# A change to a kernel

A Trainium2 kernel in Tile. Each change is traced through the code before it is run; then its result is given, and at the end why.

## The inputs

From the reference program:

~~~python
D_MODEL = 1024
BATCH = 1
SEQ = 256
DEPTH = 2
N_MIXERS = 2
N_EVEN = (DEPTH + 1) // 2
N_ODD = DEPTH // 2
ALPHA = (2.0 * DEPTH) ** 0.25
BETA_INIT = (8.0 * DEPTH) ** -0.25
LN_EPS = 1e-5
GDN_K_HEADS = 4
GDN_V_HEADS = 8
GDN_HEAD_K = 128
GDN_HEAD_V = 128
GDN_KDIM = GDN_K_HEADS * GDN_HEAD_K
GDN_VDIM = GDN_V_HEADS * GDN_HEAD_V
GDN_CONV = 4
GDN_CHUNK = 64
GDN_QKV = 2 * GDN_KDIM + GDN_VDIM
GDN_IN = GDN_QKV + GDN_VDIM + 2 * GDN_V_HEADS
GDN_EPS = 1e-6
SWA_Q_HEADS = 16
SWA_KV_HEADS = 2
SWA_GROUP = SWA_Q_HEADS // SWA_KV_HEADS
SWA_HEAD_DIM = 64
SWA_WINDOW = 128
SWA_BLOCK = 128
SWA_QDIM = SWA_Q_HEADS * SWA_HEAD_DIM
SWA_KVDIM = SWA_KV_HEADS * SWA_HEAD_DIM
SWA_IN = SWA_QDIM + 2 * SWA_KVDIM
REL_BUCKETS = 32
REL_MAX_DIST = 128
FFN_DIM = 2816
N_EXPERTS = 8
TOP_K = 2
EXPERT_DIM = 3584
kernel_name = 'hybrid_gdn_swa_moe_deepnorm'
~~~

The reference program's inputs, by name, type and shape:

~~~text
x: float32 [1, 256, 1024]
a_w_in: float32 [1, 1024, 3088]
a_conv_w: float32 [1, 4, 2048]
a_a_log: float32 [1, 8]
a_dt_bias: float32 [1, 8]
a_norm_w: float32 [1, 128]
a_w_out: float32 [1, 1024, 1024]
b_w_in: float32 [1, 1024, 1280]
b_b_in: float32 [1, 1280]
b_sinks: float32 [1, 16]
b_w_out: float32 [1, 1024, 1024]
rel_bias: float32 [32, 16]
ffn_w_gate: float32 [1, 1024, 2816]
ffn_w_up: float32 [1, 1024, 2816]
ffn_w_down: float32 [1, 2816, 1024]
moe_router: float32 [1, 1024, 8]
moe_w_gate: float32 [1, 8, 1024, 3584]
moe_w_up: float32 [1, 8, 1024, 3584]
moe_w_down: float32 [1, 8, 3584, 1024]
ln_g: float32 [2, 2, 1024]
ln_b: float32 [2, 2, 1024]
~~~

## The kernel

This version passes the check below. Parts that the changes do not touch are left out, as marked.

~~~python
import math
from contextlib import ExitStack
from itertools import chain, cycle
import concourse.bass as bass
import concourse.tile as tile
from concourse import mybir
from concourse._compat import with_exitstack
import concourse._compat as _compat
def _warn_once_fixed(msg, *args, **kwargs):
    pass
_compat.warn_once_per_call_stack = _warn_once_fixed
try:
    _compat.log.warn_once_per_call_stack = _warn_once_fixed
    bass.log.warn_once_per_call_stack = _warn_once_fixed
except Exception:
    pass
F32 = mybir.dt.float32
F32R = mybir.dt.float32r
I32 = mybir.dt.int32
AF = mybir.ActivationFunctionType
OP = mybir.AluOpType
AX = mybir.AxisListType
P = 128
D = 1024
T = 256
KC = D // P
ALPHA = 4.0 ** 0.25
LN_EPS = 1e-5
GDN_EPS = 1e-6
FFN = 2816
E = 8
NE = 8
EF = 3584
NEG = -1e30
LAG = 1
FN = (6, 6, 2)
ZN = (1, 2)
HS = P * (P + 1)
C_ID, C_TRIU, C_TRIS, C_IOTA, C_J, C_MB, C_OH = 0, 128, 256, 384, 512, 640, 768
# ... lines 40 to 46 stand in the diff
    c = np.zeros((P, C_W + D), np.float32)
    i = np.arange(P)
    c[:, C_ID:C_ID + P] = np.eye(P)
    c[:, C_TRIU:C_TRIU + P] = i[:, None] <= i[None, :]
    c[:, C_TRIS:C_TRIS + P] = i[:, None] < i[None, :]
    c[:, C_IOTA:C_IOTA + P] = i[None, :]
    c[:, C_J:C_J + P] = np.eye(P)[:, ::-1]
    for n, b in enumerate((16, 32)):
        top = i[(i // b) % 2 == 0]
        c[:, C_MB + 64 * n:C_MB + 64 * (n + 1)] = i[:, None] // b == top[None, :] // b + 1
    c[:, C_EX:C_EX + E] = P * np.arange(E)[None, :]
    c[:, C_SP:C_SP + 2] = SPARE + i[:, None] + P * np.arange(2)[None, :]
    df = np.maximum(i, 1).astype(np.float32)
    large = 16 + (np.log(df / np.float32(16)) / np.float32(math.log(8.0)) * np.float32(16)).astype(np.int32)
    bucket = np.where(i < 16, i, np.minimum(large, 31))
    c[:32, C_OH:C_OH + P] = bucket[None, :] == np.arange(32)[:, None]
    return c
@with_exitstack
def kernel_body(ctx: ExitStack, tc: tile.TileContext, A, out):
    nc = tc.nc
    V, S, G, PE = nc.vector, nc.scalar, nc.gpsimd, nc.tensor
    small = ctx.enter_context(tc.tile_pool(name="small", bufs=2))
    small.tile([P, PAD], F32, name="pad", bufs=1)
    per = ctx.enter_context(tc.tile_pool(name="per", bufs=1))
    ps_pool = ctx.enter_context(tc.tile_pool(name="ps", bufs=1, space=bass.MemoryType.PSUM))
    ps_bufs = {"mm": 2, "tr": 2, "acc": 4}
    dram = ctx.enter_context(tc.tile_pool(name="dram", bufs=1, space=bass.MemoryType.DRAM))
    ring_a = ctx.enter_context(tc.tile_pool(name="ring_a", bufs=3))
    split = ctx.enter_context(tc.tile_pool(name="split", bufs=4))
    ident = per.tile([P, P], F32, name="ident")
    cst = per.tile([P, C_EX - P], F32, name="cst")
    def cs(c, n=P):
        return cst[:, c - P:c - P + n]
    triu, tris, iota, flip = cs(C_TRIU), cs(C_TRIS), cs(C_IOTA), cs(C_J)
    def bank(tag):
        return ps_pool.tile([P, 512], F32, name=tag, tag=tag, bufs=ps_bufs[tag])
    def mm(n=512):
        return bank("mm")[:, :n]
    def trb():
        return bank("tr")
    def accb():
        return bank("acc")
    def raw_in(pool, tag, **kw):
        return lambda: pool.tile([P, 2048], F32, name="raw", tag=tag, **kw)
    base = [raw_in(ring_a, "raw")] * 3
    raws = [cycle(base)]
    def more_ring(c, name, bufs, keep=()):
        pool = c.enter_context(tc.tile_pool(name=name, bufs=bufs))
        turns = base + [raw_in(pool, "raw")] * bufs + list(keep)
        def go():
            while True:
                turns.append(turns.pop(0))
                yield turns[-1]
        raws[0] = go()
        return turns
    quanta = [4]
    behind = [None]
    turn = [None]
    subs = []
    def unit(src, a, b, pieces=1):
        raw = next(raws[0])()
        n = a * b
        for c in range(pieces):
            w = slice(c * b // pieces, (c + 1) * b // pieces)
            nc.sync.dma_start(raw[:, :n].rearrange("p (a b) -> p a b", a=a)[:, :, w], src[:, :, w])
        hi = split.tile([P, 2048], F32R, name="hi", tag="hi")
        lo = split.tile([P, 2048], F32R, name="lo", tag="lo")
        nq = quanta[0]
        with ExitStack() as late:
            if behind[0] is not None:
                late.enter_context(tc.issue_after(behind[0].ins))
            for q in range(nq):
                c = slice(q * n // nq, (q + 1) * n // nq)
                S.copy(hi[:, c], raw[:, c])
                subs.append(V.tensor_sub(lo[:, c], raw[:, c], hi[:, c].bitcast(F32)))
        return (hi[:, :n].rearrange("p (a b) -> p a b", a=a), lo[:, :n].rearrange("p (a b) -> p a b", a=a))
    def colunits(w, c0, n):
        v = w.rearrange("(k p) n -> p k n", p=P)
        if n == 512:
            return [unit(v[:, 0:4, c0:c0 + n], 4, n), unit(v[:, 4:8, c0:c0 + n], 4, n)]
        return [unit(v[:, :, c0:c0 + n], 8, n)]
    def up(n=512):
        return accb()[:, :n]
    def mm3(ps, xh, xl, whs, first, last):
        n = len(whs)
        for k, (wh, _) in enumerate(whs):
            PE.matmul(ps, xh(k), wh, start=first and k == 0, stop=False)
            PE.matmul(ps, xl(k), wh, start=False, stop=False)
        for k, (_, wl) in enumerate(whs):
            PE.matmul(ps, xh(k), wl, start=False, stop=last and k == n - 1)
    def mm3_steps(ps, xh, xl, whs, first, last):
        n = len(whs)
        for k, (wh, _) in enumerate(whs):
            PE.matmul(ps, xh(k), wh, start=first and k == 0, stop=False)
            PE.matmul(ps, xl(k), wh, start=False, stop=False)
            yield
        for k, (_, wl) in enumerate(whs):
            turn[0] = PE.matmul(ps, xh(k), wl, start=False, stop=last and k == n - 1)
            if k % 2:
                yield
    def lin_steps(xT, us, ps, n, tb):
        per_u = KC // len(us)
        for u, (wh, wl) in enumerate(us):
            yield from mm3_steps(ps, lambda k: xT[0][:, u * per_u + k, tb * P:(tb + 1) * P],
                                 lambda k: xT[1][:, u * per_u + k, tb * P:(tb + 1) * P],
                                 [(wh[:, k, :], wl[:, k, :]) for k in range(per_u)],
                                 u == 0, u == len(us) - 1)
    def rows_steps(xT, us, ps, tb, u0, nu):
        for u, (wh, wl) in enumerate(us):
            for h in range(2):
                yield from mm3_steps(ps[h], lambda k: xT[0][:, 2 * (u0 + u) + k, tb * P:(tb + 1) * P],
                                     lambda k: xT[1][:, 2 * (u0 + u) + k, tb * P:(tb + 1) * P],
                                     [(wh[:, k, h * 512:(h + 1) * 512], wl[:, k, h * 512:(h + 1) * 512]) for k in range(2)],
                                     u0 + u == 0, u0 + u == nu - 1)
    def take(steps, n):
        for _ in range(n):
            if next(steps, 0) == 0:
                return
    def lin(xT, blocks, us, ps, order):
        for bi, tb in order:
            w, c0, n, bk = blocks[bi]
            if bi not in us:
                us[bi] = colunits(w, c0, n)
            if (bi, tb) not in ps:
                ps[bi, tb] = bk(n)
            per_u = KC // len(us[bi])
            for u, (wh, wl) in enumerate(us[bi]):
                mm3(ps[bi, tb], lambda k: xT[0][:, u * per_u + k, tb * P:(tb + 1) * P],
                    lambda k: xT[1][:, u * per_u + k, tb * P:(tb + 1) * P],
                    [(wh[:, k, :], wl[:, k, :]) for k in range(per_u)],
                    u == 0, u == len(us[bi]) - 1)
    def linear(xT, w, c0, n, bank=mm):
        us = colunits(w, c0, n)
        ps = [bank(n) for _ in range(2)]
        per_u = KC // len(us)
        for u, (wh, wl) in enumerate(us):
            for tb in range(2):
                mm3(ps[tb], lambda k: xT[0][:, u * per_u + k, tb * P:(tb + 1) * P],
                    lambda k: xT[1][:, u * per_u + k, tb * P:(tb + 1) * P],
                    [(wh[:, k, :], wl[:, k, :]) for k in range(per_u)],
                    u == 0, u == len(us) - 1)
        return ps
    def linear_rows(xT, w, nfc, done, tail, ahead=()):
        v = w.rearrange("(f p) n -> p f n", p=P)
        nu = nfc // 2
        ps = [[accb(), accb()] for _ in range(2)]
        def part(u, wts, tb):
            wh, wl = wts
            for h in range(2):
                mm3(ps[tb][h], lambda k: xT[0][:, 2 * u + k, tb * P:(tb + 1) * P],
                    lambda k: xT[1][:, 2 * u + k, tb * P:(tb + 1) * P],
                    [(wh[:, k, h * 512:(h + 1) * 512], wl[:, k, h * 512:(h + 1) * 512]) for k in range(2)],
                    u == 0, u == nu - 1)
        for u in range(nu - tail):
            wts = unit(v[:, 2 * u:2 * u + 2, :], 2, D)
            for tb in range(2):
                part(u, wts, tb)
        last = [unit(v[:, 2 * u:2 * u + 2, :], 2, D) for u in range(nu - tail, nu)]
        for tb in range(2):
            for n, wts in enumerate(last):
# ... lines 207 to 209 left out
            behind[0] = done(tb, ps[tb])
        ahead[1]()
    def split4(src, dst, tb, g):
        p = trb()
        for c in range(4):
            PE.transpose(p[:, c * P:(c + 1) * P], src[:, c * P:(c + 1) * P], ident)
        pv = p.rearrange("p (c t) -> p c t", c=4)
        hi = dst[0][:, 4 * g:4 * g + 4, tb * P:(tb + 1) * P]
        S.copy(hi, pv)
        V.tensor_sub(dst[1][:, 4 * g:4 * g + 4, tb * P:(tb + 1) * P], pv, hi.bitcast(F32))
    def splitT(src, dst, tb):
        for g in range(2):
            split4(src[:, 512 * g:512 * (g + 1)], dst, tb, g)
    def new_xT(name, t):
        return tuple(per.tile([P, KC, T], F32R, name=name + n, tag=t + n) for n in "hl")
    def rsqrt(out, a, shape):
        t = small.tile(shape, F32, name="rs_t", tag="rs_t%d" % len(shape))
        hx = small.tile(shape, F32, name="rs_h", tag="rs_h%d" % len(shape))
        V.tensor_scalar(t.bitcast(I32), a.bitcast(I32), 1, None, op0=OP.logical_shift_right)
        V.tensor_scalar(hx, a, -0.5, None, op0=OP.mult)
        V.tensor_scalar(out.bitcast(I32), t.bitcast(I32), -1, 0x5f3759df, op0=OP.mult, op1=OP.add)
        for _ in range(3):
            if shape == [P, 1]:
                V.scalar_tensor_tensor(t, out, hx, out, op0=OP.mult, op1=OP.mult)
# ... lines 234 to 236 left out
            V.scalar_tensor_tensor(out, t, 1.5, out, op0=OP.add, op1=OP.mult)
    x = [per.tile([P, D], F32, name="x%d" % tb) for tb in range(2)]
    def ln_params(n, queue=None):
        i, j = divmod(n, 2)
        gb = per.tile([P, 2, D], F32, name="lngb", tag="lngb")
        g, b = gb[:, 0], gb[:, 1]
        for t, w in ((g, "ln_g"), (b, "ln_b")):
            (queue or nc.sync).dma_start(t, A[w][i, j:j + 1, :].to_broadcast([P, D]))
        return g, b
    def layer_norm(xt, g, b):
# ... lines 247 to 253 left out
        V.tensor_scalar(ve, mv[:, 1:2], LN_EPS, None, op0=OP.add)
        rsqrt(rs, ve, [P, 1])
        for c in range(2):
            s = slice(c * 512, (c + 1) * 512)
            V.scalar_tensor_tensor(xt[:, s], xt[:, s], mv[:, 0:1], g[:, s], op0=OP.subtract, op1=OP.mult)
            last = V.scalar_tensor_tensor(xt[:, s], xt[:, s], rs, b[:, s], op0=OP.mult, op1=OP.add)
        return last
    def norm(lnp, name):
        def done(tb, ps):
            for h in range(2):
                s = slice(h * 512, (h + 1) * 512)
                V.scalar_tensor_tensor(x[tb][:, s], x[tb][:, s], ALPHA, ps[h], op0=OP.mult, op1=OP.add)
            last = layer_norm(x[tb], *lnp)
            return last
        return done
    def norm_and_split(lnp, dst, name):
        def done(tb, ps):
            last = norm(lnp, name)(tb, ps)
            splitT(x[tb], dst, tb)
            return last
        return done
    nc.scalar.dma_start(ident, A["consts"][:, 0:P])
    for tb in range(2):
        for h in range(2):
            nc.sync.dma_start(x[tb][:, h * 512:(h + 1) * 512], A["x"][0, tb * P:(tb + 1) * P, h * 512:(h + 1) * 512])
    gctx = ctx.enter_context(ExitStack())
    xT = new_xT("x0T", "A")
    for tb in range(2):
        splitT(x[tb], xT, tb)
    gp = gctx.enter_context(tc.tile_pool(name="gdn", bufs=1))
    tokp = gctx.enter_context(tc.tile_pool(name="tok", bufs=3))
    w_in = A["a_w_in"][0]
    def project(c0):
        ps = linear(xT, w_in, c0, 512)
        tk = tokp.tile([P, 2, 512], F32, name="tk", tag="tk", bufs=1)
        for tb in range(2):
            S.copy(tk[:, tb, :], ps[tb])
# ... lines 291 to 306 left out
    for tb in range(2):
# ... lines 308 to 321 left out
    for tb in range(2):
# ... lines 323 to 340 left out
    G.tensor_scalar(m0, t0, 0.0, None, op0=OP.max)
    G.tensor_scalar(y0, m0, -2.0, None, op0=OP.mult)
    G.tensor_tensor(y0, y0, t0, op=OP.add)
    S.activation(y0, y0, AF.Exp)
    G.tensor_scalar(beta, ba[:, :, 0, :], -85.0, None, op0=OP.max)
    S.activation(beta, beta, AF.Exp, scale=-1.0)
    G.tensor_scalar(s0, y0, 2.0, None, op0=OP.add)
    V.reciprocal(s0, s0)
    G.tensor_tensor(s0, s0, y0, op=OP.mult)
    G.tensor_tensor(s2, s0, s0, op=OP.mult)
    G.tensor_scalar(w0, s2, 1.0 / 17.0, 1.0 / 15.0, op0=OP.mult, op1=OP.add)
    for c in (13, 11, 9, 7, 5, 3, 1):
        G.tensor_tensor(w0, w0, s2, op=OP.mult)
        G.tensor_scalar(w0, w0, 1.0 / c, None, op0=OP.add)
    G.tensor_tensor(w0, w0, s0, op=OP.mult)
    G.tensor_scalar(w0, w0, 2.0, None, op0=OP.mult)
    G.tensor_tensor(t0, m0, w0, op=OP.add)
# ... lines 358 to 360 left out
    for tb in range(2):
# ... lines 362 to 369 left out
    for tb in range(2):
# ... lines 371 to 384 left out
    V.tensor_scalar(beta, beta, 1.0, None, op0=OP.add)
# ... lines 386 to 421 left out
    for tb in range(2):
# ... lines 423 to 439 left out
    for tb in range(2):
# ... lines 441 to 444 left out
    for tb in range(2):
        nc.sync.dma_start(A16[64 * tb:64 * tb + 64], blocks(dA, tb))
    for tb in range(2):
# ... lines 448 to 458 left out
    for tb in range(2):
        nc.sync.dma_start(blocks(dD, tb), D16[64 * tb:64 * tb + 64])
    for tb in range(2):
# ... lines 462 to 474 left out
        for tb in range(2):
# ... lines 476 to 491 left out
    for tb in range(2):
# ... lines 493 to 499 left out
    def z_steps(half):
        us = colunits(w_in, 2048 + 512 * half, 512)
        ps = [mm() for _ in range(2)]
        for tb in range(2):
# ... lines 504 to 511 left out
    zero = A["consts"][:, C_W:]
# ... lines 513 to 552 left out
    before = None
# ... lines 554 to 615 left out
        V.tensor_scalar(ms, ms, GDN_EPS, None, op0=OP.add)
# ... lines 617 to 636 left out
    for _ in fill:
# ... lines 638 to 644 left out
    us = {}
# ... lines 646 to 652 left out
    with ExitStack() as fctx:
        more_ring(fctx, "ring_f", 2)
        fp = fctx.enter_context(tc.tile_pool(name="ffn", bufs=2))
        NF = FFN // P
        hT = tuple(fp.tile([P, NF, T], F32R, name=n, bufs=1) for n in ("hTh", "hTl"))
# ... lines 658 to 666 left out
        def hidden(pg, pu, tb, c0, n):
# ... lines 668 to 675 left out
            hi = hT[0][:, f0:f0 + nf, tb * P:(tb + 1) * P]
# ... lines 677 to 682 left out
        ps = {}
        for tb in range(2):
            lin(xT, head, us, ps, [(0, tb), (1, tb)])
            hidden(ps[0, tb], ps[1, tb], tb, 0, 512)
        c0 = 512
        while c0 < FFN:
            n = min(512, FFN - c0)
            pg = linear(xT, fwg, c0, n)
            pu = linear(xT, fwu, c0, n, up)
# ... lines 692 to 696 left out
        us = {}
# ... lines 698 to 700 left out
    rt = ctx.enter_context(tc.tile_pool(name="route", bufs=1))
    rw = rt.tile([P, KC, E], F32, name="rw")
    if "moe_router" in A:
        nc.gpsimd.dma_start(rw, A["moe_router"][0].rearrange("(k p) e -> p k e", p=P))
    with ExitStack() as actx:
        raws[0] = cycle(base)
        early = actx.enter_context(tc.tile_pool(name="att_in", bufs=1))
        ap_ = actx.enter_context(tc.tile_pool(name="att", bufs=1))
# ... lines 709 to 713 left out
        bT = early.tile([P, H, T], F32, name="bT")
        nc.gpsimd.dma_start(bT, bass.AP(tensor=rd.tensor, offset=rd.offset, ap=[[1, P], [384, H], [1, T]]))
        qT = early.tile([P, 8, T], F32, name="aqT")
        kT = early.tile([P, 2, T], F32, name="akT")
        vt = ap_.tile([P, 2, P], F32, name="avt")
        def kv_heads(pkv, tb):
# ... lines 720 to 725 left out
            p = trb()
            for kv in range(2):
                PE.matmul(p[:, kv * P:(kv + 1) * P], kd[:, kv].rearrange("p a d -> p (a d)"), flip, start=True, stop=True)
            PE.matmul(p[:, T:T + P], flip, vd, start=True, stop=True)
            S.copy(kT[:, :, (1 - tb) * P:(2 - tb) * P], p[:, :T].rearrange("p (k t) -> p k t", k=2))
            V.tensor_copy(vt[:, 1 - tb, :], p[:, T:T + P])
        def q_heads(pq, blk, tb):
            qk = early.tile([P, 512], F32, name="qk", tag="qk", bufs=2)
            V.tensor_add(qk, pq, bin_[:, 512 * blk:512 * (blk + 1)])
            p = trb()
            for c in range(4):
                PE.transpose(p[:, c * P:(c + 1) * P], qk[:, c * P:(c + 1) * P], ident)
            S.copy(qT[:, 4 * blk:4 * blk + 4, tb * P:(tb + 1) * P], p.rearrange("p (c t) -> p c t", c=4))
        nsnk = ap_.tile([P, H], F32, name="nsnk")
        V.tensor_scalar(nsnk, snk, -1.0, None, op0=OP.mult)
        aT = new_xT("aT", "B")
        def proj(bi, tb):
            p = mm(256) if bi == 0 else up()
            yield from lin_steps(xT, us[bi], p, 256 if bi == 0 else 512, tb)
# ... lines 745 to 751 left out
        def load_wo(n):
            for _ in range(n):
                u = len(wos)
                wos.append(unit(wo[:, 2 * u:2 * u + 2, :], 2, D))
        done_groups = set()
        def out_rows(tb, u0, n):
            while not {(tb, u // 2) for u in range(u0, u0 + n)} <= done_groups:
                yield
            if tb not in pso:
                pso[tb] = [accb(), accb()]
            yield from rows_steps(aT, wos[u0:u0 + n], pso[tb], tb, u0, 4)
        class Unit:
# ... lines 764 to 769 left out
            def scores(self):
                g, s, hs, hg = self.g, self.s, self.hs, self.hg
                pss = mm()
                for n, h in enumerate(self.hl):
                    PE.matmul(pss[:, n * g.nk:(n + 1) * g.nk],
                              qT[64 * s:64 * s + 64, 4 * g.gk + h // 2, g.tb * P:(g.tb + 1) * P],
                              kT[64 * s:64 * s + 64, g.gk, T - g.nk:], start=True, stop=True)
                sc = self.sc = ap_.tile([P, g.hb, g.nk], F32, name="sc", tag="sc", bufs=6)
                V.scalar_tensor_tensor(sc, pss.rearrange("p (h k) -> p h k", h=g.hb), -0.125, bT[:, hg, :g.nk],
                                       op0=OP.mult, op1=OP.subtract)
                V.tensor_reduce(g.mn[:, hs], sc, axis=AX.X, op=OP.min)
                V.tensor_tensor(g.mn[:, hs], g.mn[:, hs], nsnk[:, hg], op=OP.min)
                for n, h in enumerate(self.hl):
                    S.activation(sc[:, n], sc[:, n], AF.Exp, bias=g.mn[:, h:h + 1], scale=-1.0,
                                 accum_out=g.den[:, h:h + 1])
            def turn(self):
                g = self.g
                p = trb()
                for q in range(4):
                    n, c = divmod(q, g.nc)
                    PE.transpose(p[:, q * P:(q + 1) * P], self.sc[:, n, c * P:(c + 1) * P], ident)
                self.pt = ap_.tile([P, 4, P], F32, name="pt", tag="pt", bufs=4)
                (S.copy if self.s == 0 else V.tensor_copy)(self.pt, p.rearrange("p (n t) -> p n t", n=4))
            def values(self):
                g = self.g
                if g.po is None:
                    g.po = accb()
                for n, h in enumerate(self.hl):
                    for c in range(g.nc):
                        PE.matmul(g.po[:, h * 64:(h + 1) * 64], self.pt[:, n * g.nc + c, :],
# ... lines 800 to 803 left out
        class Group:
            def __init__(self, tb, gk):
                self.tb, self.gk, self.nk, self.po = tb, gk, P * (tb + 1), None
                self.nc, self.hb = self.nk // P, 512 // self.nk
# ... lines 808 to 811 left out
            def finish(self):
# ... lines 813 to 822 left out
                done_groups.add((self.tb, self.gk))
        def run(steps):
            for _ in steps:
# ... lines 826 to 828 left out
        def attend(groups, steps, n):
            for tb, gk in groups:
                units.extend(Group(tb, gk).units)
            while pos_[0] < len(units):
                units[pos_[0]].scores()
                pos_[0] += 1
                take(steps, n)
# ... lines 836 to 840 left out
                take(steps, n)
        def drain(steps, n):
            while pos_[2] < len(units):
# ... lines 844 to 846 left out
                take(steps, n)
# ... lines 848 to 851 left out
        us[2] = colunits(w_in, 512, 512)
        run(proj(1, 0))
        steps = chain(proj(0, 1), proj(2, 0))
        attend([(0, 0)], steps, FN[0])
        run(steps)
        steps = chain(proj(1, 1), proj(2, 1))
        attend([(0, 1)], steps, FN[1])
        run(steps)
        load_wo(4)
        steps = chain(out_rows(0, 0, 2), out_rows(0, 2, 2))
        attend([(1, 0), (1, 1)], steps, FN[2])
        drain(steps, FN[2])
        run(steps)
    x3T = per.tile([P, KC, T], F32, name="x3T", tag="Ah")
    onesP = rt.tile([P, P], F32, name="onesP")
    G.memset(onesP, 1.0)
    before = rt.tile([P, E, E], F32, name="before")
    G.memset(before, 1.0)
    G.affine_select(before, before, [[1, E], [-1, E]], OP.is_gt, 0.0, base=0, channel_multiplier=0)
    sel, gate, pos, rank = (rt.tile([P, 2, E], F32, name=n) for n in ("sel", "gate", "pos", "rank"))
    def logits(tb):
        for g in range(2):
            p = trb()
            for c in range(4):
                PE.transpose(p[:, c * P:(c + 1) * P], x[tb][:, (4 * g + c) * P:(4 * g + c + 1) * P], ident)
            S.copy(x3T[:, 4 * g:4 * g + 4, tb * P:(tb + 1) * P], p.rearrange("p (c t) -> p c t", c=4))
        plg = mm(E)
        for k in range(KC):
            done = PE.matmul(plg, x3T[:, k, tb * P:(tb + 1) * P], rw[:, k, :], start=k == 0, stop=k == KC - 1)
        return plg, done
    def route(tb, plg, done):
        lg = rt.tile([P, E], F32, name="lg%d" % tb)
        V.tensor_copy(lg, plg)
        sq = [P, E, E]
        gt_, eq_ = (rt.tile(sq, F32, name=n + str(tb)) for n in ("gt", "eq"))
        le, lo_ = lg[:, :, None].to_broadcast(sq), lg[:, None, :].to_broadcast(sq)
        V.tensor_tensor(eq_, lo_, le, op=OP.is_equal)
        V.tensor_tensor(gt_, lo_, le, op=OP.is_gt)
        V.tensor_mul(eq_, eq_, before)
        V.tensor_add(gt_, gt_, eq_)
        V.tensor_reduce(rank[:, tb], gt_, axis=AX.X, op=OP.add)
        V.tensor_scalar(sel[:, tb], rank[:, tb], 2.0, None, op0=OP.is_lt)
        pps = mm(E)
        with tc.issue_after(done.ins):
            if tb == 0:
                PE.matmul(pps[:, 0:E], tris, sel[:, 0, :], start=True, stop=True)
            else:
                PE.matmul(pps[:, 0:E], onesP, sel[:, 0, :], start=True, stop=False)
                PE.matmul(pps[:, 0:E], tris, sel[:, 1, :], start=False, stop=True)
        V.tensor_copy(pos[:, tb], pps)
        return lg
    def gates(tb, lg):
        mx1 = rt.tile([P, 1], F32, name="mx%d" % tb)
        V.tensor_reduce(mx1, lg, axis=AX.X, op=OP.max)
        gs = gate[:, tb]
        V.tensor_scalar(gs, lg, mx1, None, op0=OP.subtract)
        S.activation(gs, gs, AF.Exp)
        V.tensor_mul(gs, gs, sel[:, tb])
        gden = rt.tile([P, 1], F32, name="gden%d" % tb)
        V.tensor_reduce(gden, gs, axis=AX.X, op=OP.add)
        V.reciprocal(gden, gden)
        V.tensor_scalar(gs, gs, gden, None, op0=OP.mult)
    norm(lnp, "x3")(0, pso[0])
    for _ in out_rows(1, 0, 4):
        pass
    with tc.issue_after(turn[0].ins):
        lg0 = logits(0)
    with tc.issue_after(norm(lnp, "x3")(1, pso[1]).ins):
        lg1 = logits(1)
        lgs = [route(0, *lg0), route(1, *lg1)]
    wg_, wu_, wd_ = A["moe_w_gate"][0], A["moe_w_up"][0], A["moe_w_down"][0]
    cnt = rt.tile([P, 1], F32, name="cnt")
    cnti = rt.tile([1, 1], I32, name="cnti")
    keyi = rt.tile([P, 2, 2], I32, name="keyi")
    place = rt.tile([P, C_W - C_EX], F32, name="place")
    nc.gpsimd.dma_start(place, A["consts"][:, C_EX:C_W])
    gat2 = rt.tile([P, 2, 2], F32, name="gat2")
    x3d = dram.tile([T, D], F32, name="x3d")
    def places():
        sq = [P, 2, E]
        row, spill, one, val = (rt.tile(sq, F32, name=n) for n in ("row", "spill", "one", "val"))
        G.tensor_tensor(row, pos, place[:, None, :E].to_broadcast(sq), op=OP.add)
        G.tensor_tensor(spill, place[:, E:, None].to_broadcast(sq), row, op=OP.subtract)
        G.tensor_scalar(val, pos, float(P), None, op0=OP.is_ge)
        G.tensor_tensor(spill, spill, val, op=OP.mult)
        G.tensor_tensor(row, row, spill, op=OP.add)
        key = rt.tile([P, 2, 2], F32, name="key")
        for j in range(2):
            G.tensor_scalar(one, rank, float(j), None, op0=OP.is_equal)
            for src, dst in ((row, key), (gate, gat2)):
                G.tensor_tensor(val, one, src, op=OP.mult)
                V.tensor_reduce(dst[:, j], val, axis=AX.X, op=OP.add)
        V.tensor_copy(keyi, key)
    def at(j, tb):
# ... lines 946 to 984 stand in the diff
                          start=tb == 0 and k % 4 == 0, stop=tb == 1 and k % 4 == 3)
            if e == 0:
                for k in range(KC):
                    pick(k, 0)
            for g in range(2):
                p = pg[g] if e == 0 else trb()
                for k in range(4 * g, 4 * g + 4):
                    if e == 0:
# ... lines 993 to 1019 stand in the diff
            places()
        for j in range(2):
            for tb in range(2):
                nc.gpsimd.indirect_dma_start(out=xs[:, :], out_offset=at(j, tb), in_=x[tb][:, :], in_offset=None)
        for tb in range(2):
            nc.gpsimd.dma_start(x3d[tb * P:(tb + 1) * P], x[tb])
# ... lines 1026 to 1118 stand in the diff
                    V.scalar_tensor_tensor(ys, p, gate[:, tb, e:e + 1], ys, op0=OP.mult, op1=OP.add)
        def collect(j, tb):
            yt = per.tile([P, D], F32, name="yt", tag="x%d" % tb)
            nc.gpsimd.indirect_dma_start(out=yt[:, :], out_offset=None, in_=ys_[:, :], in_offset=at(j, tb))
            yield
            V.scalar_tensor_tensor(y[tb], yt, gat2[:, j, tb:tb + 1], y[tb], op0=OP.mult, op1=OP.add)
        stages, before_ = [], []
# ... lines 1126 to 1158 stand in the diff
            whole = b == NB - 1 or b % 2
            if what == "gate":
# ... lines 1161 to 1197 stand in the diff
                    for tb in range(2):
                        y.append(yy[:, tb])
# ... lines 1200 to 1206 stand in the diff
                    for c in late:
                        next(c)
# ... lines 1209 to 1216 stand in the diff
                    kept = (e, keep(e))
                    next(kept[1])
        finish(NE - 1)
    cv = nc.values_load(cnti[0:1, 0:1], min_val=0, max_val=T)
    with tc.If(cv > P):
        with tc.For_i(0, E, 1) as ei, ExitStack() as octx:
            op_ = octx.enter_context(tc.tile_pool(name="over", bufs=1))
            pse = op_.tile([P, 3, 2], F32, name="pse")
            for n, t in enumerate((pos, sel, gate)):
                V.tensor_copy(pse[:, n, :], t[:, :, bass.ds(ei, 1)].rearrange("p t e -> p (t e)"))
            V.tensor_scalar(pse[:, 0, :], pse[:, 0, :], -float(P), None, op0=OP.add)
            P2 = op_.tile([P, 2, P], F32, name="P2")
            for tb in range(2):
                V.tensor_scalar(P2[:, tb, :], iota, pse[:, 0, tb:tb + 1], pse[:, 1, tb:tb + 1],
                                op0=OP.is_equal, op1=OP.mult)
            xo = [op_.tile([P, D], F32, name="xo%d" % tb) for tb in range(2)]
            for tb in range(2):
                nc.sync.dma_start(xo[tb], x3d[tb * P:(tb + 1) * P])
            xg2 = op_.tile([P, KC, P], F32, name="xg2")
            for k4 in range(2):
                p = trb()
                for kk in range(4):
                    k = 4 * k4 + kk
                    for tb in range(2):
                        PE.matmul(p[:, kk * P:(kk + 1) * P], xo[tb][:, k * P:(k + 1) * P], P2[:, tb, :],
                                  start=tb == 0, stop=tb == 1)
                S.copy(xg2[:, 4 * k4:4 * k4 + 4, :].rearrange("p a c -> p (a c)"), p)
            ya = [accb() for _ in range(2)]
            for b in range(NB):
                ps = []
                for n, w in enumerate((wg_, wu_)):
                    wt = op_.tile([P, KC, 512], F32, name="wt", tag="wt", bufs=2)
                    nc.sync.dma_start(wt, w[bass.ds(ei, 1)].rearrange("e (k p) n -> p (e k) n", p=P)[:, :, 512 * b:512 * (b + 1)])
                    p = mm()
                    for k in range(KC):
                        PE.matmul(p, xg2[:, k, :], wt[:, k, :], start=k == 0, stop=k == KC - 1)
                    ps.append(p)
                s_ = op_.tile([P, 512], F32, name="os", tag="os", bufs=2)
                S.activation(s_, ps[0], AF.Silu)
                V.tensor_mul(s_, s_, ps[1])
                p = trb()
                for f in range(4):
                    PE.transpose(p[:, f * P:(f + 1) * P], s_[:, f * P:(f + 1) * P], ident)
                h2 = op_.tile([P, 512], F32, name="h2", tag="h2", bufs=2)
                S.copy(h2, p)
                wt = op_.tile([P, 4, D], F32, name="wt2", tag="wt", bufs=2)
                nc.sync.dma_start(wt, wd_[bass.ds(ei, 1)].rearrange("e (k p) n -> p (e k) n", p=P)[:, 4 * b:4 * b + 4, :])
                for h in range(2):
                    for f in range(4):
                        PE.matmul(ya[h], h2[:, f * P:(f + 1) * P], wt[:, f, h * 512:(h + 1) * 512],
                                  start=b == 0 and f == 0, stop=b == NB - 1 and f == 3)
            p = trb()
            for tb in range(2):
                PE.transpose(p[:, tb * P:(tb + 1) * P], P2[:, tb, :], ident)
            PT2 = op_.tile([P, T], F32, name="PT2")
            S.copy(PT2, p[:, :T])
            y2 = op_.tile([P, D], F32, name="y2")
            for h in range(2):
                S.copy(y2[:, h * 512:(h + 1) * 512], ya[h])
                for tb in range(2):
                    p = trb()
                    PE.matmul(p, PT2[:, tb * P:(tb + 1) * P], y2[:, h * 512:(h + 1) * 512], start=True, stop=True)
                    ys = y[tb][:, h * 512:(h + 1) * 512]
                    V.scalar_tensor_tensor(ys, p, pse[:, 2, tb:tb + 1], ys, op0=OP.mult, op1=OP.add)
    g, b = lnp
    mv = small.tile([P, 2, 2], F32, name="fin_mv")
    for tb in range(2):
# ... lines 1284 to 1288 left out
    V.tensor_scalar(ve, mv[:, :, 1], LN_EPS, None, op0=OP.add)
    rsqrt(rs, ve, [P, 2])
    for i in range(4):
        tb, s = i // 2, slice(i % 2 * 512, (i % 2 + 1) * 512)
        ys = y[tb][:, s]
        V.scalar_tensor_tensor(ys, ys, mv[:, tb, 0:1], g[:, s], op0=OP.subtract, op1=OP.mult)
        V.scalar_tensor_tensor(ys, ys, rs[:, tb:tb + 1], b[:, s], op0=OP.mult, op1=OP.add)
# ... lines 1296 to 1299 left out
def kernel(**inputs):
# ... lines 1301 to 1305 left out
    for name in _INS + ["consts"]:
        a = constants() if name == "consts" else _np.ascontiguousarray(inputs[name])
        arrays["in_%s_dram" % name] = a
        A[name] = nc.dram_tensor("in_%s_dram" % name, a.shape, mybir.dt.from_np(a.dtype), kind="ExternalInput").ap()
    out = nc.dram_tensor("out_0_dram", (1, T, D), F32, kind="ExternalOutput").ap()
# ... lines 1311 to 1314 left out
~~~

## The check

Each version is built for the chip and then run in the instruction-level simulator with its race detector on. The run must end, and the outputs must be finite and agree with the reference within bounds. A version can fail by a data race, a semaphore race, a deadlock, NaN or inf, wrong values, a read of memory that it has not written, or a refusal by the build. The simulator fills memory that was never written with NaN and refuses most reads of bytes that still belong to an earlier tile. Tile gives a tile its slot at its first write; tiles of one tag take their slots in the order in which the code first writes them, while other ready work may be reordered; a deadlock over slots is found when the kernel is built.

## Change 1, to the kernel above

~~~diff
--- before.py
+++ after.py
@@ -40,7 +40,7 @@
 C_EX, C_SP, C_W = 896, 904, 906
 SPARE = E * P
 ROWS = SPARE + T
-HALF = P // 2
+LEVELS = (64, 80, 96, 112, 128)
 PAD = 30
 def constants():
     import numpy as np
@@ -946,39 +946,27 @@
         return bass.IndirectOffsetOnAxis(ap=keyi[:, j, tb:tb + 1], axis=0)
     with ExitStack() as mctx:
         ylng = [raw_in(per, t) for t in ("Bh", "lngb")]
-        turns = more_ring(mctx, "ring_m", 2, [raw_in(per, t) for t in ("Al", "Bl", "Ah")] + ylng)
+        turns = more_ring(mctx, "ring_m", 4, [raw_in(per, t) for t in ("Al", "Bl", "Ah")] + ylng
+                          + [raw_in(split, t) for t in ("hi", "lo") for _ in range(4)])
         mp = mctx.enter_context(tc.tile_pool(name="moe", bufs=2))
         Pe = {}
         xr = {}
-        def onehot(e, halves=False):
+        xg = {}
+        muls = []
+        def onehot(e):
             Pe[e] = mp.tile([P, 2, P], F32, name="Pe", tag="Pe", bufs=1)
             with ExitStack() as late:
                 if e:
-                    late.enter_context(tc.issue_after(subs[-1].ins))
+                    late.enter_context(tc.issue_after(muls[-1].ins))
                 for tb in range(2):
                     placed = V.tensor_scalar(Pe[e][:, tb, :], iota, pos[:, tb, e:e + 1], sel[:, tb, e:e + 1],
                                              op0=OP.is_equal, op1=OP.mult)
-                if halves:
-                    p2 = rt.tile([P, 2], F32, name="p2")
-                    V.tensor_scalar(p2[:, 0:1], cnts[:, e:e + 1], float(HALF), float(T), op0=OP.is_gt, op1=OP.mult)
-                    V.tensor_scalar(p2, pos[:, :, e], p2[:, 0:1], float(HALF), op0=OP.add, op1=OP.add)
-                    half = mp.tile([P, P], F32, name="half", tag="low")
-                    for tb in range(2):
-                        V.tensor_scalar(half[:, :P], iota, p2[:, tb:tb + 1], sel[:, tb, e:e + 1],
-                                        op0=OP.is_equal, op1=OP.mult)
-                        V.tensor_add(Pe[e][:, tb, :], Pe[e][:, tb, :], half[:, :P])
             return placed
-        def packed(both, p, lo):
-            v = both.rearrange("p (k l c) -> p k l c", l=2, c=HALF)
-            p, lo = (t.rearrange("p (k c) -> p k c", c=P)[:, :, :HALF] for t in (p, lo))
-            S.copy(v[:, :, 0], p)
-            S.copy(v[:, :, 1], lo.bitcast(F32))
         def fetch(e):
             xr[e] = per.tile([P, D], F32, name="xr", tag="x0")
             nc.gpsimd.dma_start(xr[e], xs[e * P:(e + 1) * P])
         def gather(e):
-            xg = mp.tile([P, 2, KC, P], F32R, name="xg", tag="xg")
-            xp[e] = mp.tile([P, KC * P], F32R, name="xp", tag="xp") if e else None
+            xg[e] = mp.tile([P, KC, P], F32, name="xg", tag="xg")
             pg = [accb() if e == 0 else None for _ in range(2)]
             def pick(k, tb):
                 PE.matmul(pg[k // 4][:, (k % 4) * P:(k % 4 + 1) * P], x[tb][:, k * P:(k + 1) * P], Pe[e][:, tb, :],
@@ -993,27 +981,18 @@
                         pick(k, 1)
                     else:
                         PE.transpose(p[:, k % 4 * P:(k % 4 + 1) * P], xr[e][:, k * P:(k + 1) * P], ident)
-                hi, lo = (xg[:, n, 4 * g:4 * g + 4, :].rearrange("p a c -> p (a c)") for n in range(2))
-                S.copy(hi, p)
-                V.tensor_sub(lo, p, hi.bitcast(F32))
-                if e:
-                    packed(xp[e][:, 512 * g:512 * (g + 1)], p, lo)
-            return xg
-        xg, xp = {}, {}
+                (S.copy if g else V.tensor_copy)(xg[e][:, 4 * g:4 * g + 4, :].rearrange("p a c -> p (a c)"), p)
         placed = onehot(0)
-        xg[0] = gather(0)
+        gather(0)
         pcn = trb()
         for tb in range(2):
             PE.matmul(pcn[:, :E], onesP, sel[:, tb, :], start=tb == 0, stop=tb == 1)
+        cntsi = rt.tile([1, E], I32, name="cntsi")
+        V.tensor_copy(cntsi, pcn[0:1, :E])
         V.tensor_reduce(cnt, pcn[:, :E], axis=AX.X, op=OP.max)
         V.tensor_copy(cnti, cnt[0:1, :])
-        cnts = rt.tile([P, E], F32, name="cnts")
-        V.tensor_copy(cnts, pcn[:, :E])
-        cntsi = rt.tile([1, E], I32, name="cntsi")
-        V.tensor_copy(cntsi, cnts[0:1, :])
-        fold = mp.tile([P, P], F32R, name="fold", bufs=1)
-        G.memset(fold.bitcast(F32), 0.0)
-        S.copy(fold[:, :HALF], ident[:, HALF:])
+        zero = mp.tile([P, 512], F32R, name="zero", bufs=1)
+        G.memset(zero.bitcast(F32), 0.0)
         with tc.issue_after(placed.ins):
             for tb in range(2):
                 gates(tb, lgs[tb])
@@ -1026,93 +1005,67 @@
         NB = EF // 512
         acc, flags = {}, {}
         y = []
-        def arms(e, heavy, light):
-            if e == 0:
-                return heavy()
+        def arms(e, body):
             if e not in flags:
                 flags[e] = nc.values_load(cntsi[0:1, e:e + 1], engines=(mybir.EngineType.PE,), min_val=0, max_val=T)
-            with tc.If(flags[e] > HALF) as c:
-                heavy()
-            with c.Else():
-                light()
-        def addlow(ps, low):
-            PE.matmul(ps, fold, low, start=False, stop=True, skip_group_check=True)
-        def low(ps):
-            t = mp.tile([P, 512], F32R, name="low", tag="low")
-            S.copy(t, ps)
-            return t
-        def mm2(ps, x, k0, ws, first, last):
-            n = len(ws[0])
-            for i, w in enumerate(ws[0] + ws[1]):
-                PE.matmul(ps, x[:, (k0 + i % n) * P:(k0 + i % n + 1) * P], w, start=first and i == 0, stop=last and i == 2 * n - 1)
-        def gateup(e, b, us, ps, then=lambda: None):
-            x = xg[e].rearrange("p l k c -> p l (k c)")
+            def among(levels):
+                if len(levels) == 1:
+                    return body(levels[0])
+                with tc.If(flags[e] > levels[0]) as c:
+                    among(levels[1:])
+                with c.Else():
+                    body(levels[0])
+            among(LEVELS)
+        def gateup(e, b, us, ps):
             nk, k0 = (4, 0) if len(ps) == 1 else (2, 4 * (b % 2))
-            first, last = (len(ps) == 1 or b % 2 == n for n in range(2))
-            def parts():
-                for u, ws in enumerate(us):
-                    for h, p in enumerate(ps):
-                        yield p, k0 + nk * u, [[w[:, k, h * 512:(h + 1) * 512] for k in range(nk)] for w in ws], \
-                            first and u == 0, last and u == 1
-            def heavy():
-                for p, k1, (wh, wl), a, z in parts():
-                    mm3(p, lambda k: x[:, 0, (k1 + k) * P:(k1 + k + 1) * P], lambda k: x[:, 1, (k1 + k) * P:(k1 + k + 1) * P],
-                        list(zip(wh, wl)), a, z)
-            def light():
-                for p, k1, ws, a, z in parts():
-                    mm2(p, xp[e], k1, ws, a, z)
-                then()
-            arms(e, heavy, light)
-        def down(e, b, hT, us, then=lambda: None):
+            def body(n):
+                for i in range(2 * nk):
+                    for c in range(4 * len(ps)):
+                        PE.matmul(ps[c // 4][:, c % 4 * P:c % 4 * P + n], us[i // nk][:, i % nk, c * P:(c + 1) * P],
+                                  xg[e][:, k0 + i, :n], start=k0 + i == 0 and c % 4 == 0,
+                                  stop=k0 + i == KC - 1 and c % 4 == 3)
+            arms(e, body)
+        def down(e, b, hT, us):
             if b == 0:
                 acc[e] = [accb() for _ in range(2)]
-            def heavy():
-                for u, (wh, wl) in enumerate(us):
-                    for h in range(2):
-                        mm3(acc[e][h], lambda k: hT[0][:, 0, (2 * u + k) * P:(2 * u + k + 1) * P],
-                            lambda k: hT[0][:, 1, (2 * u + k) * P:(2 * u + k + 1) * P],
-                            [(wh[:, k, h * 512:(h + 1) * 512], wl[:, k, h * 512:(h + 1) * 512]) for k in range(2)],
-                            b == 0 and u == 0, b == NB - 1 and u == 1)
-            def light():
-                for u, ws in enumerate(us):
-                    for h in range(2):
-                        mm2(acc[e][h], hT[1], 2 * u, [[w[:, k, h * 512:(h + 1) * 512] for k in range(2)] for w in ws],
-                            b == 0 and u == 0, b == NB - 1 and u == 1)
-                then()
-            arms(e, heavy, light)
-        def turned(s, e):
-            p = trb()
-            for f in range(4):
-                PE.transpose(p[:, f * P:(f + 1) * P], s[:, f * P:(f + 1) * P], ident)
-            hT = mp.tile([P, 2, 512], F32R, name="hT", tag="hT")
-            hp = mp.tile([P, 512], F32R, name="hp", tag="hp") if e else None
-            S.copy(hT[:, 0], p)
-            V.tensor_sub(hT[:, 1], p, hT[:, 0].bitcast(F32))
-            if e:
-                packed(hp, p, hT[:, 1])
-            return hT, hp
+                for a in acc[e]:
+                    PE.matmul(a, zero[:, :P], zero, start=True, stop=False, skip_group_check=True)
+            def body(n):
+                for f in range(4):
+                    for c in range(KC):
+                        PE.matmul(acc[e][c // 4][:, c % 4 * P:c % 4 * P + n], us[f // 2][:, f % 2, c * P:(c + 1) * P],
+                                  hT[:, f * P:f * P + n], start=False,
+                                  stop=b == NB - 1 and f == 3 and c % 4 == 3, skip_group_check=True)
+            arms(e, body)
+        def turned(e):
+            yT = mp.tile([P, D], F32, name="yT", bufs=1)
+            V.tensor_copy(yT[:, :512], acc[e][0])
+            S.copy(yT[:, 512:], acc[e][1])
+            yield
+            for g in range(2):
+                p = trb()
+                for c in range(4):
+                    PE.transpose(p[:, c * P:(c + 1) * P], yT[:, (4 * g + c) * P:(4 * g + c + 1) * P], ident)
+                yield p
         def keep(e):
+            steps = turned(e)
+            next(steps)
+            yield
             yt = per.tile([P, D], F32, name="yt", tag="x1")
-            lows = [low(a) for a in acc[e]]
-            yield
-            if e:
-                arms(e, lambda: None, lambda: [addlow(acc[e][h], lows[h]) for h in range(2)])
-            for h in range(2):
-                S.copy(yt[:, h * 512:(h + 1) * 512], acc[e][h])
+            for g, p in enumerate(steps):
+                (S.copy if g else V.tensor_copy)(yt[:, g * 512:(g + 1) * 512], p)
             nc.gpsimd.dma_start(ys_[e * P:(e + 1) * P], yt)
+        PT = mp.tile([P, T], F32R, name="PT", bufs=1)
         def finish(e):
-            PT = mp.tile([P, T], F32R, name="PT", bufs=1)
-            p = trb()
-            for tb in range(2):
-                PE.transpose(p[:, tb * P:(tb + 1) * P], Pe[e][:, tb, :], ident)
-            S.copy(PT, p[:, :T])
-            for h in range(2):
+            steps = turned(e)
+            next(steps)
+            for h, pt in enumerate(steps):
                 yh = mp.tile([P, 512], F32R, name="yh", tag="msg")
-                yl = mp.tile([P, 512], F32R, name="yl", tag="low")
-                S.copy(yh, acc[e][h])
-                V.tensor_sub(yl, acc[e][h], yh.bitcast(F32))
+                yl = mp.tile([P, 512], F32R, name="yl", tag="msg")
+                S.copy(yh, pt)
+                V.tensor_sub(yl, pt, yh.bitcast(F32))
                 for tb in range(2):
-                    p = trb()
+                    p = mm()
                     PE.matmul(p, PT[:, tb * P:(tb + 1) * P], yh, start=True, stop=False)
                     PE.matmul(p, PT[:, tb * P:(tb + 1) * P], yl, start=False, stop=True)
                     ys = y[tb][:, h * 512:(h + 1) * 512]
@@ -1126,33 +1079,30 @@
         for e in range(NE):
             for bs in ((0, 1), (2, 3), (4, 5), (6,)):
                 stages += [(what, e, b) for what in ("gate", "up") for b in bs]
+                stages.append(("held", e, bs[-1]))
                 stages += [("down",) + d for d in before_]
-                stages.append(("held", e, bs[-1]))
                 before_ = [(e, b) for b in bs]
         stages += [("down",) + d for d in before_]
+        def whole_unit(src, a, b):
+            raw = next(raws[0])()[:, :a * b].rearrange("p (a b) -> p a b", a=a)
+            nc.sync.dma_start(raw, src)
+            return raw
         def loads(what, e, b):
             if what == "down":
-                behind[0] = None
                 v = wd_[e].rearrange("(f p) n -> p f n", p=P)
-                return [unit(v[:, 4 * b + 2 * u:4 * b + 2 * u + 2, :], 2, D) for u in range(2)]
-            w = (wg_ if what == "gate" else wu_)[e]
-            behind[0] = placed if (e, b) == (0, 1) or (e, b, what) == (0, 0, "up") else None
+                return [whole_unit(v[:, 4 * b + 2 * u:4 * b + 2 * u + 2, :], 2, D) for u in range(2)]
+            v = (wg_ if what == "gate" else wu_)[e].rearrange("(k p) n -> p k n", p=P)
             if b == NB - 1:
-                return colunits(w, 512 * b, 512)
+                return [whole_unit(v[:, 4 * u:4 * u + 4, 512 * b:512 * (b + 1)], 4, 512) for u in range(2)]
             k0, c0 = 4 * (b % 2), 1024 * (b // 2)
-            v = w.rearrange("(k p) n -> p k n", p=P)
-            return [unit(v[:, k0 + 2 * u:k0 + 2 * u + 2, c0:c0 + 1024], 2, 1024) for u in range(2)]
+            return [whole_unit(v[:, k0 + 2 * u:k0 + 2 * u + 2, c0:c0 + 1024], 2, 1024) for u in range(2)]
         work = [s for s in stages if s[0] != "held"]
         nexts = iter(work[1:])
-        hT, held, mine, late, kept = {}, [], [], [], None
+        hT, mine, late, kept = {}, [], [], None
         ready = {work[0]: loads(*work[0])}
-        def turn_one():
-            e, b, s = held.pop(0)
-            hT[e, b] = turned(s, e)
         for what, e, b in stages:
             if what != "held":
                 nxt = next(nexts, None)
-                quanta[0] = 1 if e or b > 1 else 4
                 if nxt:
                     ready[nxt] = loads(*nxt)
                 us = ready.pop((what, e, b))
@@ -1161,37 +1111,27 @@
                 if b % 2 == 0:
                     pgs = [mm() for _ in range(1 if whole else 2)]
                 gateup(e, b, us, pgs)
-                if held:
-                    turn_one()
                 if whole:
-                    lgs_ = [low(p) if e else None for p in pgs]
+                    for n, pg in enumerate(pgs):
+                        s_ = mp.tile([P, 512], F32, name="msg", tag="msg")
+                        S.activation(s_, pg, AF.Silu)
+                        mine.append((b - len(pgs) + 1 + n, s_))
                 if kept is not None and (e, b) == (kept[0] + 1, 2):
                     next(kept[1], None)
                     kept = None
             elif what == "up":
                 if b % 2 == 0:
                     pus = [up() for _ in range(1 if whole else 2)]
-                gateup(e, b, us, pus, lambda: [addlow(p, l) for p, l in zip(pgs, lgs_)] if whole else None)
-                if held:
-                    turn_one()
-                if whole:
-                    for n, (pg, pu) in enumerate(zip(pgs, pus)):
-                        s_ = mp.tile([P, 512], F32, name="msg", tag="msg")
-                        S.activation(s_, pg, AF.Silu)
-                        mine.append((b - len(pgs) + 1 + n, pu, low(pu) if e else None, s_))
-                if b == 1 and e + 1 < NE:
+                gateup(e, b, us, pus)
+                if b == 3 and e + 1 < NE:
                     fetch(e + 1)
-                if b == 3 and e + 1 < NE:
-                    xg[e + 1] = gather(e + 1)
+                if b == 6 and e + 1 < NE:
+                    gather(e + 1)
             elif what == "held":
-                if e:
-                    arms(e, lambda: None, lambda: [addlow(pu, lu_) for _, pu, lu_, _ in mine])
-                for bb, pu, _, s_ in mine:
-                    V.tensor_mul(s_, s_, pu)
-                    held.append((e, bb, s_))
+                for (bb, s_), pu in zip(mine, pus):
+                    hT[e, bb] = mp.tile([P, 512], F32, name="hT", tag="hT", bufs=4)
+                    muls.append(V.tensor_mul(hT[e, bb], s_, pu))
                 mine.clear()
-                if (e, b) == (NE - 1, NB - 1):
-                    turn_one()
                 if (e, b) == (NE - 2, NB - 1):
                     turns.remove(ylng[0])
                     yy = per.tile([P, 2, D], F32, name="y", tag="Bh")
@@ -1200,7 +1140,7 @@
                         nc.gpsimd.dma_start(y[tb], x3d[tb * P:(tb + 1) * P])
                         G.tensor_scalar(y[tb], y[tb], ALPHA, None, op0=OP.mult)
                 if e == NE - 1 and b > 1:
-                    with tc.issue_after(subs[-1].ins):
+                    with tc.issue_after(muls[-1].ins):
                         for c in late:
                             next(c, None)
                     late = [collect(b // 2 - 1, tb) for tb in range(2)] if b < NB - 1 else []
@@ -1209,8 +1149,12 @@
                 if (e, b) == (NE - 1, 1):
                     turns.remove(ylng[1])
                     lnp = ln_params(3, nc.gpsimd)
+                    onehot(e)
                 if (e, b) == (NE - 1, 5):
-                    onehot(e, True)
+                    p = trb()
+                    for tb in range(2):
+                        PE.transpose(p[:, tb * P:(tb + 1) * P], Pe[e][:, tb, :], ident)
+                    S.copy(PT, p[:, :T])
             else:
                 down(e, b, hT.pop((e, b)), us)
                 if b == NB - 1 and e < NE - 1:
~~~

### Trace

1. The hunks, in order.
- `HALF` gives way to `LEVELS = (64, 80, 96, 112, 128)`.
- `ring_m` goes from 2 to 4 buffers, and four `hi` and four `lo` turns of `split` join the ring. `onehot` loses `halves` and follows `muls[-1]`. `xg[e]` is one F32 `[P, 8, 128]` tile.
- `gather` copies PSUM into `xg[e]`. `cntsi` is read from `pcn`. `zero` `[P, 512]` replaces `fold`.
- `arms` nests four Ifs, expert 0 included. `gateup` and `down` hold the weights stationary and write `n` columns per 128-column block of the `mm` and `acc` banks. `down` opens with a zero matmul. `turned`, `keep` and `finish` go through `yT`, `tr`, `mm` and `msg`.
- `held` moves ahead of `down`. `whole_unit` loads weights unsplit.
- Silu moves to the gate stage. `fetch` is at b=3 and `gather` at b=6. `hT` has 4 buffers.
- `issue_after` takes `muls[-1]`.
- `onehot(7)` is at held (7,1), and `PT` is written at held (7,5).

2. Space. The old `moe` pool in KiB per partition: Pe 1, low 4, xg 16, xp 8, fold 0.5, hT 8, hp 4, PT 1, msg 4, total 46.5. The new pool: Pe 1, xg 8, zero 2, yT 4, PT 1, msg 4, hT 8, total 28. `ring_m` adds 2 × 8 = 16. The net change is −2.5 KiB. The `hi` and `lo` raws are `[P, 2048]` of 4 bytes, the size those tags already have. PSUM stays at 2 + 2 + 4 banks.

3. Ring slots. The turns number 3 + 4 + 3 + 2 + 8 = 20. A stage takes 2 units and one stage is loaded ahead, so the code needs 4 live units. Each tag appears as many times as it has buffers, so a slot is asked for again 20 units later (18 after the two removals). Its reader has run by then. Does `yy` (tag `Bh`) block? A `Bh` raw can at most belong to the next work stage, down (6,4), which needs only `hT` and `acc[6]`. The same holds for `lngb` and down (6,6). No cycle forms.

4. PSUM and `moe` slots, by hand.
- Gate (0,0) and (0,1) hold 2 `mm` banks. The two Silus take both `msg` slots and free the banks.
- Up (0,0) and (0,1) hold 2 `acc` banks, after `gather(0)` has drained its two. Held (0,1) frees `msg` and those banks and fills 2 `hT`.
- Held (0,3) brings `hT` to 4 of 4. Down (0,0) takes `acc[0]`, two banks, and downs 0 and 1 free two `hT`.
- Up (0,4) takes the other two banks: 4 of 4.
- At the boundary, up (1,0) and (1,1) stand beside `acc[0]`: 4 banks. Down (0,6) ends the group, and `next(steps)` copies both banks into `yT`. `acc[1]` is first written at down (1,0), later.
- `yT` has one buffer, read by the transposes at gate (e+1,2), before the next `keep`.
- In `finish`, `yh` and `yl` fill `msg` for h=0, and the two matmul pairs release them before h=1.
Every tag stays within its count.

5. Operands. `us[..][:, k, c*P:(c+1)*P]` is F32 `[128,128]` and `xg[e][:, k, :n]` is F32 `[128,n]`, both in SBUF, with outputs inside one bank. For a pair, nk=2, i runs 0..3, c runs 0..7, and k0 is 0 then 4, so k covers 0..7 and the columns 0..1023. For b=6, nk=4, i runs 0..7 and c runs 0..3. In `down`, f runs 0..3 over rows 4b..4b+3, matching `hT` block f. `zero` is written whole by `G.memset` in SBUF before its first matmul. `V.tensor_mul(hT, s_, pu)` has one PSUM input. The earlier uses of the name `zero` lie in lines left out.

6. Accumulation flags. In `gateup`, `start=k0 + i == 0 and c % 4 == 0` fires once per bank. The Trainium skill, "PSUM — Partial Sum Buffer", states that such a matmul clears the written-bits over the bank and leaves the data, and that later groups on disjoint columns overwrite where bits are clear. Blocks c=1..3 therefore overwrite at k=0 and add afterwards. In `down`, the zero matmul writes all 512 columns, so every later matmul adds onto 0. The sums are right, and the whole-bank reads `V.tensor_copy(yT[:, :512], acc[e][0])` and `S.copy(yT[:, 512:], acc[e][1])` find written bytes.

7. Level choice. `among` picks 64 for a count up to 64, 80 for 65..80, and so on, with 128 above 112. The level never falls below the count, up to 128, and the overflow loop covers the rest. `cntsi` is written from `pcn[0:1, :E]` before the first `values_load`. Each of 256 tokens selects 2 experts, so the eight counts sum to 512 and average 64. At least one expert has a count of 64 or less, so some expert runs with n below 128 on any input.

8. Who writes the gate bank before Silu reads it? `pgs = [mm() ...]` are new tiles. Their only writers are `PE.matmul(ps[c // 4][:, c % 4 * P:c % 4 * P + n], ...)`. For n=64 these cover columns 0..63, 128..191, 256..319 and 384..447. The reader is `S.activation(s_, pg, AF.Silu)`, with `pg` the full 512 columns from `mm()`. Columns 64..127 of each block are read without any write under this tile's name. The `start` flag clears bits, not data (step 6). The zero matmul stands only in `down`. The old `mm3` and `mm2` wrote `p` over all 512 columns, and that cover left with them. The `mm` slots were filled by earlier tiles, such as the attention scores and projections, so the bytes belong to an earlier tile. The simulator refuses that read. It comes at gate (e,1) of the first expert with a count of 112 or less, most likely expert 0.

9. The up banks have the same gap. `V.tensor_mul(hT[e, bb], s_, pu)` reads 512 columns of an `acc` tile written on n of each 128. This read follows the Silu, since it needs `s_`.

10. Would the stale columns reach the output? `down` reads `hT[:, f * P:f * P + n]` only, so they would not. The fault is the read itself.

11. The remaining moves.
- `fetch(e+1)` at up 3 precedes `gather(e+1)` at up 6, and `xg` has 2 buffers for experts e and e+1.
- `keep(6)` completes its store at gate (7,2), before `collect` is created at held (7,3). The `x1` slot passes in code order.
- `muls` is non-empty at held (7,1).
- `PT` is written at held (7,5), ahead of `finish`. Without `halves`, `Pe[7]` maps rows 0..127 by `pos`, which matches `yh` and `yl`. Rows past n are zero.

12. Weighing. Steps 2 to 5 show no shortage of space, no slot cycle and no illegal operand, so the build is expected to go through. The sums are right. The read in step 8 occurs on every schedule, and by step 7 on every input. It precedes the like read in step 9. The forecast is a refused read of PSUM columns still held by an earlier tile, at `S.activation(s_, pg, AF.Silu)`.

Verdict before the run: it reads memory that it has not written, or goes out of bounds (chance of passing: 13 in 100).

### Result

The version read memory that it had not written, or went out of bounds.

~~~text
RuntimeError: Attempt to read data for psum tensor mm_4297 (id: 205) accessed memory that's potentially conflicting with
  - mm_3959 (line 82, id: 188)
~~~

## Trying a fix

Step 8 found this fault: `mm_4297` (id 205) is the gate tile read, and `mm_3959` (id 188) the earlier holder, made at line 82 in `bank`. Step 9's `acc` tiles have the same gap. Every column needs a write before the If, since `n` is chosen at run time.

~~~diff
--- before.py
+++ after.py
@@ -1019,10 +1019,13 @@
         def gateup(e, b, us, ps):
             nk, k0 = (4, 0) if len(ps) == 1 else (2, 4 * (b % 2))
+            if b % 2 == 0:
+                for p in ps:
+                    PE.matmul(p, zero[:, :P], zero, start=True, stop=False, skip_group_check=True)
             def body(n):
                 for i in range(2 * nk):
                     for c in range(4 * len(ps)):
                         PE.matmul(ps[c // 4][:, c % 4 * P:c % 4 * P + n], us[i // nk][:, i % nk, c * P:(c + 1) * P],
-                                  xg[e][:, k0 + i, :n], start=k0 + i == 0 and c % 4 == 0,
-                                  stop=k0 + i == KC - 1 and c % 4 == 3)
+                                  xg[e][:, k0 + i, :n], start=False,
+                                  stop=k0 + i == KC - 1 and c % 4 == 3, skip_group_check=True)
             arms(e, body)
         def down(e, b, hT, us):
~~~

One zero matmul per new gate or up bank writes all 512 columns and sets their bits, so blocks add onto 0 and columns past `n` read as 0. Even `b` opens every pair and also b=6. No tile or bank is added, and first writes keep code order. The main risk is a later fault, in `keep` or `finish`, that the early stop hid; a pass is the likelier outcome. Chance of passing: 77 in 100.

The patched version passed the check.

The run confirms that defined gate and up banks let the check end well; the patched version was not run on a chip. The patch cures the fault and keeps the level-wide matmuls, at the price of one 512-column zero matmul per gate or up bank. The try's "needs a write before the If" is too strict: a write of each column before its reader, on every arm, suffices. The gate and up halves were not tested apart. `down` already clears its banks.

## Why change 1 failed

The rule comes from the check: most reads of bytes that still belong to an earlier tile are refused. For reads such as the Silu and the `tensor_mul` here, a tile may be read over 512 columns only if all 512 were written under its name. Before the change, `mm3` and `mm2` wrote every column of each gate and up bank, which protected both readers.

The Trainium skill, "PSUM — Partial Sum Buffer", states that bytes a matmul leaves unwritten keep their old data and stay readable, so the simulator is stricter than the page. `down` reads only `hT[:, f * P:f * P + n]`, so stale columns would not have reached the output. The patch makes the two reads defined; it does not change the values that `down` takes.

The trace in hindsight. Step 8 decided it, by setting the n-column writer against the 512-column Silu read; step 7 made it certain on any input. The recounts hold: 46.5 and 28 KiB, net −2.5, 20 turns, counts summing to 512. Step 8 guessed at "most likely expert 0" and at the earlier owners of the slot; the message names no expert and no use for the earlier tile. Step 5 left the earlier uses of `zero` to lines not printed, though the earlier binding `zero = A["consts"][:, C_W:]` is printed. The error arose in the run, so the build's acceptance of space and slots (steps 2 to 4) was already settled. The message names an `mm` tile, not `acc`, which fits ranking step 8 before step 9. The patched version passed, so the check found no fault beyond the gaps of steps 8 and 9.

To carry over. When a change narrows the writes of a tile to part of it, as the matmul outputs in PSUM here, compare the bytes written under that tile's name with the bytes each later reader takes. Outside its own output, `start=True` clears written-bits only, so it does not cover the columns left out.
